# A change to a kernel

A Trainium2 kernel in raw Bass. Each change is traced through the code before it is run; then its result is given, and at the end why.

## The inputs

From the reference program:

~~~python
D_MODEL = 1024
BATCH = 1
SEQ = 256
DEPTH = 1
HEAD_DIM = 64
SWA_HEADS = 8
SWA_KV_HEADS = 2
SWA_WINDOW = 128
SWA_BLOCK = 128
MOBA_HEADS = 8
MOBA_BLOCK = 256
MOBA_TOPK = 3
MOBA_Q_CHUNK = 16
N_EXPERTS = 64
TOP_K = 8
N_GROUPS = 8
TOPK_GROUPS = 4
EXPERT_FF = 256
SHARED_FF = 256
ROUTED_SCALE = 2.5
DISPATCH_BLOCK = 128
DEEPNORM_ALPHA = (2.0 * DEPTH) ** 0.25
DEEPNORM_BETA = (8.0 * DEPTH) ** -0.25
LN_EPS = 1e-5
NEG_INF = -1e30
SWA_Q_W = SWA_HEADS * HEAD_DIM
SWA_KV_W = SWA_KV_HEADS * HEAD_DIM
MOBA_W = MOBA_HEADS * HEAD_DIM
IN_COLS = SWA_Q_W + 2 * SWA_KV_W + 3 * MOBA_W + 2 * D_MODEL
kernel_name = "hybrid_swa_moba_gated_moe_deepnorm"
F32 = jnp.float32
_drawn_inputs = setup_inputs
def setup_inputs(seed: int = 0) -> dict:
    key = jax.random.key(seed)
    ks = jax.random.split(key, 18)
    D, L, E, F = D_MODEL, DEPTH, N_EXPERTS, EXPERT_FF
    nrm = jax.random.normal
    col_scale = np.ones((IN_COLS,), np.float32)
    va0 = SWA_Q_W + SWA_KV_W
    col_scale[va0:va0 + SWA_KV_W] = DEEPNORM_BETA
    vb0 = SWA_Q_W + 2 * SWA_KV_W + 2 * MOBA_W
    col_scale[vb0:vb0 + MOBA_W] = DEEPNORM_BETA
    return {
        "x": nrm(ks[0], (BATCH, SEQ, D), F32),
        "w_in": nrm(ks[1], (L, D, IN_COLS), F32) * (D ** -0.5) * jnp.asarray(col_scale),
        "swa_sinks": nrm(ks[2], (L, SWA_HEADS), F32) * 0.5,
        "w_branch_swa": nrm(ks[3], (L, SWA_Q_W, D), F32) * (SWA_Q_W ** -0.5) * DEEPNORM_BETA,
        "w_branch_moba": nrm(ks[4], (L, MOBA_W, D), F32) * (MOBA_W ** -0.5) * DEEPNORM_BETA,
        "w_out": nrm(ks[5], (L, D, D), F32) * (D ** -0.5) * DEEPNORM_BETA,
        "ln1_g": 1.0 + 0.05 * nrm(ks[6], (L, D), F32),
        "ln1_b": 0.02 * nrm(ks[7], (L, D), F32),
        "w_router": nrm(ks[8], (L, D, E), F32) * (D ** -0.5),
        "router_bias": 0.01 * nrm(ks[9], (L, E), F32),
        "w_exp_gate": nrm(ks[10], (L, E, D, F), F32) * (D ** -0.5) * DEEPNORM_BETA,
        "w_exp_up": nrm(ks[11], (L, E, D, F), F32) * (D ** -0.5) * DEEPNORM_BETA,
        "w_exp_down": nrm(ks[12], (L, E, F, D), F32) * (F ** -0.5) * DEEPNORM_BETA,
        "w_sh_gate": nrm(ks[13], (L, D, SHARED_FF), F32) * (D ** -0.5) * DEEPNORM_BETA,
        "w_sh_up": nrm(ks[14], (L, D, SHARED_FF), F32) * (D ** -0.5) * DEEPNORM_BETA,
        "w_sh_down": nrm(ks[15], (L, SHARED_FF, D), F32) * (SHARED_FF ** -0.5) * DEEPNORM_BETA,
        "ln2_g": 1.0 + 0.05 * nrm(ks[16], (L, D), F32),
        "ln2_b": 0.02 * nrm(ks[17], (L, D), F32),
    }
def setup_inputs(seed=0):
    import zlib
    import numpy as np
    out = dict(_drawn_inputs(seed))
    spreads = {}
    factors = {'swa_sinks': 8.0, 'router_bias': 2.677, 'ln2_b': 2.881}
    for name, (base, spread) in spreads.items():
        noise = np.random.default_rng([zlib.crc32(name.encode()), seed]).standard_normal(out[name].shape)
        drawn = base * np.exp(spread * noise) if base else spread * noise
        out[name] = __import__('jax').numpy.asarray(drawn.astype(out[name].dtype))
    for name, factor in factors.items():
        out[name] = (out[name] * factor).astype(out[name].dtype)
    return out
~~~

## The kernel

This version passes the check below. Parts that the changes do not touch are left out, as marked.

~~~python
from contextlib import ExitStack
import concourse.bass as bass
from concourse import mybir
F32 = mybir.dt.float32
F32R = mybir.dt.float32r
BF16 = mybir.dt.bfloat16
I32 = mybir.dt.int32
ALU = mybir.AluOpType
ACT = mybir.ActivationFunctionType
AX_X = mybir.AxisListType.X
P = 128
SEQ = 256
TILES = SEQ // P
D = 1024
KC = D // P
HEAD_DIM = 64
SWA_HEADS = 8
MOBA_HEADS = 8
N_EXPERTS = 64
# ... lines 20 to 25 left out
LN_EPS = 1e-5
NEG_INF = -1e30
BIG = 3e38
# ... lines 29 to 34 stand in the diff
W_UP = KC * FF
W_DOWN = 2 * KC * FF
SLOTS = 64
PAIRS = N_EXPERTS // 2
ROUNDS = SEQ // SLOTS
# ... lines 40 to 45 stand in the diff
ATT_SCALE = HEAD_DIM ** -0.5
QKV_UNITS = 16
GATE_UNITS = 2 * D // P
UNITS = QKV_UNITS + GATE_UNITS
def heads_of(pair):
    if pair < SWA_PAIRS:
# ... lines 52 to 58 left out
def block_program(nc, x, w_in, swa_sinks, w_branch_swa, w_branch_moba, w_out, ln1_g, ln1_b, w_router, router_bias,
                  w_exp_gate, w_exp_up, w_exp_down, w_sh_gate, w_sh_up, w_sh_down, ln2_g, ln2_b, out):
    with ExitStack() as ctx:
        def sem(name):
            return ctx.enter_context(nc.semaphore(name))
# ... lines 64 to 70 stand in the diff
        def at(name, offset, shape, dt=F32):
            n = mybir.dt.size(dt)
            for s in shape:
                n *= s
            assert sbuf_base + 4 * offset + n <= sbuf_end, name
            return nc.alloc_sbuf_tensor_at(name, [P, *shape], dt, offset=sbuf_base + 4 * offset)
        ring = at("ring", ring_at, [RING, SLOT])
        h_sb = at("h_sb", h_at, [TILES, D])
        ident = at("ident", const_at, [P])
        before = at("before", const_at + 128, [P], BF16)
# ... lines 81 to 86 stand in the diff
        q_moba = at("q_moba", work_at + 1024, [4, SEQ])
        k_swa = at("k_swa", work_at + 2048, [SEQ])[:, :]
        v_swa = at("v_swa", work_at + 2304, [TILES, P])[:, :, :]
        k_moba = at("k_moba", work_at + 2560, [4, SEQ])
        v_moba = at("v_moba", work_at + 3584, [TILES, 512])
        prob = at("prob", work_at + 4608, [2, 2, 384])
        hT = at("hT", work_at + 6144, [KC, SEQ])
        dist_swa = at("dist_swa", work_at + 8192, [384])
        dist_moba = at("dist_moba", work_at + 8576, [384])
        ln1_gb = at("ln1_gb", work_at + 2560, [2, D])
        sh_silu = at("sh_silu", work_at + 3072, [2, SEQ])
        sh_hidT = at("sh_hidT", work_at + 3584, [2, SEQ])
# ... lines 99 to 109 left out
        def piece(base, at, shape):
            n = 1
            for s in shape:
                n *= s
            v = base[:, at:at + n]
            if len(shape) == 2:
                v = v.rearrange("p (a b) -> p a b", b=shape[1])
            if len(shape) == 3:
                v = v.rearrange("p (a b c) -> p a b c", b=shape[1], c=shape[2])
            return v
# ... lines 120 to 140 left out
        masked = piece(tables, 768, (TILES, N_EXPERTS))
        expert_top = piece(tables, 896, (TILES, 8))
        expert_marked = piece(tables, 912, (TILES, N_EXPERTS))
        weight_sum = piece(tables, 1040, (TILES, 1))
        weight_inv = piece(tables, 1042, (TILES, 1))
# ... lines 146 to 164 stand in the diff
        branch_in = [sem("branch_swa_in"), sem("branch_moba_in")]
        w_out_in = [sem("w_out_in0"), sem("w_out_in1")]
        shared_in, sinks_in, router_in, bias_in = sem("shared_in"), sem("sinks_in"), sem("router_in"), sem("bias_in")
        ln1_in, ln2_in = sem("ln1_in"), sem("ln2_in")
# ... lines 169 to 175 stand in the diff
        scores_done, biased_done, max_done, exp_done = sem("scores_done"), sem("biased_done"), sem("max_done"), sem("exp_done")
# ... lines 177 to 183 stand in the diff
        shared_gu, shared_silu, shared_hid, shared_done = sem("shared_gu"), sem("shared_silu"), sem("shared_hid"), sem("shared_done")
        choose_ready, choose_w_ready = sem("choose_ready"), sem("choose_w_ready")
        gather_lo, gather_hi, xg_lo, xg_hi = sem("gather_lo"), sem("gather_hi"), sem("xg_lo"), sem("xg_hi")
        gate_up_done, silu_done, hid_ready = sem("gate_up_done"), sem("silu_done"), sem("hid_ready")
        turned, turned_ready = sem("turned"), sem("turned_ready")
        down_lo, down_hi, y_top_ready, y_ready = sem("down_lo"), sem("down_hi"), sem("y_top_ready"), sem("y_ready")
        choice_ready, part_ready, rem_ready = sem("choice_ready"), sem("part_ready"), sem("rem_ready")
        moe_done, round_ready = sem("moe_done"), sem("round_ready")
        R_LO, R_HI, R_GU, R_T = bank[0], bank[1], bank[2], bank[3]
        acc = [bank[4], bank[5], bank[6], bank[7]]
        w_out_bank = [bank[0], bank[1], bank[6], bank[7]]
        def static_zero(*counts):
            return all(isinstance(c, int) for c in counts) and sum(counts) == 0
# ... lines 197 to 202 left out
        def slot_down(s):
            return ring[:, s, W_DOWN:SLOT].rearrange("p (c n) -> p c n", c=FF // P)
        def chunk_view(c):
            w = min(CHUNK, IN_COLS - c * CHUNK)
            return ring[:, c, 0:KC * w].rearrange("p (k n) -> p k n", k=KC), w
        block = ctx.enter_context(nc.Block())
        PER_ROUND = [len(range(s, PAIRS, UNROLL)) for s in range(UNROLL)]
        def unit_outputs():
# ... lines 211 to 222 stand in the diff
                    res.append((k_moba[:, u - 10, :], b[:, 0:SEQ]))
# ... lines 224 to 244 stand in the diff
                sp.dma_start(b0[64 * i:64 * i + 64], w_branch_swa[0, 256 * i:256 * i + 256].rearrange("(c p) n -> p c n", p=64)).then_inc(branch_in[0], 16)
            sp.wait_ge(proj_done, 12)
            sp.dma_start(ring[:, 1, 0:4 * D].rearrange("p (c n) -> p c n", c=4),
                         w_branch_moba[0].rearrange("(c p) n -> p c n", p=P)).then_inc(branch_in[1], 16)
            w_out_v = w_out[0].rearrange("(k p) n -> p k n", p=P)
            sp.wait_ge(proj_done, QKV_UNITS)
            sp.dma_start(ring[:, 2, :].rearrange("p (k n) -> p k n", k=6), w_out_v[:, 0:6]).then_inc(w_out_in[0], 16)
            sp.wait_ge(proj_done, QKV_UNITS + 6)
            sp.dma_start(ring[:, 3, 0:2 * D].rearrange("p (k n) -> p k n", k=2), w_out_v[:, 6:8]).then_inc(w_out_in[1], 16)
            sp.wait_ge(proj_done, QKV_UNITS + 12)
            sp.dma_start(slot_gate(4), w_sh_gate[0].rearrange("(k p) f -> p k f", p=P)).then_inc(shared_in, 16)
            sp.dma_start(slot_up(4), w_sh_up[0].rearrange("(k p) f -> p k f", p=P)).then_inc(shared_in, 16)
            sp.dma_start(slot_down(4), w_sh_down[0].rearrange("(c p) n -> p c n", p=P)).then_inc(shared_in, 16)
            sp.wait_ge(att_ready, HEAD_PAIRS)
            sp.wait_ge(proj_done, UNITS)
            for i, v in enumerate((ln1_g, ln1_b)):
                sp.dma_start(ln1_gb[:, i, :], v[0:1, :].partition_broadcast(P)).then_inc(ln1_in, 16)
            load_expert(5, 5)
            sp.wait_ge(branch_done, KC)
            for e in (0, 1):
                load_expert(e, e)
# ... lines 266 to 273 stand in the diff
                    for j in range(UNROLL):
                        load_pair(it * UNROLL + j, j, rnd)
                for q in range(LOADS_PEELED + turns * UNROLL, PAIRS):
                    load_pair(q, q % UNROLL, rnd)
            load_rest(0)
            sp.wait_ge(over_ready, 1)
            more = sp.value_load(over[0:1, 0:1], min_val=0, max_val=1)
            with sp.If(more == 1):
                with sp.Fori(1, ROUNDS) as rnd:
                    sp.wait_ge(down_hi, rnd * PAIRS)
                    for q in range(LOADS_PEELED):
                        for i in range(2):
                            load_expert(2 * q + i, 2 * q + i)
                    load_rest(rnd)
                sp.wait_ge(down_hi, ROUNDS * PAIRS)
            sp.wait_ge(down_hi, PAIRS - 2)
# ... lines 290 to 296 stand in the diff
        def _(pool):
            n = 0
# ... lines 299 to 306 stand in the diff
            for dist in (dist_swa, dist_moba):
                step(pool.iota(dist[:, 0:256], [[1, 256]], base=-P, channel_multiplier=-1, allow_small_or_imprecise_dtypes=True))
                step(pool.iota(dist[:, 256:384], [[1, P]], base=0, channel_multiplier=-1, allow_small_or_imprecise_dtypes=True))
# ... lines 310 to 315 left out
            step(pool.memset(ones[:, :], 1.0))
            step(pool.affine_select(out=before[:, :], in_=ones[:, :], compare_op=ALU.is_gt, fill=0.0,
                                    base=0, pattern=[[1, P]], channel_multiplier=-1))
# ... lines 319 to 330 stand in the diff
                    pool.wait_ge(part_ready, 2)
                    pool.tensor_tensor(h_part[2][:, :, :], h_rem, h_part[1][:, :, :], ALU.subtract).then_inc(part_ready, 1)
        @block.scalar
# ... lines 334 to 339 stand in the diff
                act.activation(hT[:, 0:4, t * P:(t + 1) * P], bank[4 + 2 * t][:, :].rearrange("p (k n) -> p k n", k=4),
                               ACT.Copy).then_inc(xT_act, 1)
            units = unit_outputs()
            for u in range(0, QKV_UNITS, 2):
                act.wait_ge(proj_done, u + 1)
                act.activation(units[u][0], units[u][1], ACT.Copy).then_inc(proj_act, 1)
            act.wait_ge(sinks_in, 16)
            for pr in range(HEAD_PAIRS):
# ... lines 348 to 358 left out
                for g in (2 * pr, 2 * pr + 1):
                    act.wait_ge(proj_done, QKV_UNITS + g + 1)
                    act.activation(gates[:, g, :], bank[g % 2][:, 0:SEQ], ACT.Exp, scale=-1.0).then_inc(proj_act, 1)
                for h in range(2):
                    act.wait_ge(prob_turned, 2 * pr + h + 1)
# ... lines 364 to 383 stand in the diff
                           ACT.Exp, scale=-1.0).then_inc(logit_exp, 1)
            act.wait_ge(rem_ready, 1)
            act.activation(h_part[1][:, :, :], h_rem, ACT.Copy).then_inc(part_ready, 1)
            for c in range(2):
                act.wait_ge(shared_gu, c + 1)
                act.activation(sh_silu[:, c, :], bank[4 + 2 * c][:, 0:SEQ], ACT.Silu).then_inc(shared_silu, 1)
            def take_lo(n, rnd):
                act.wait_ge(gather_lo, rnd * PAIRS + n + 1)
                act.activation(xg[:, 0:4, :], R_LO[:, :].rearrange("p (k n) -> p k n", k=4), ACT.Copy).then_inc(xg_lo, 1)
            def take_turned(p, j, rnd, what):
# ... lines 394 to 396 left out
                if "choice" in what:
                    if not static_zero(p + 1, rnd):
                        act.wait_ge(choice_ready, rnd * PAIRS + p + 1)
                    last = act.activation(choice_wT[:, :], R_T[:, 256:512], ACT.Copy, accum_out=place_weight[(j + 1) % UNROLL])
                last.then_inc(turned_ready, 1)
            def pair(p, j, rnd, last):
                act.wait_ge(gate_up_done, rnd * PAIRS + p + 1)
# ... lines 404 to 409 stand in the diff
                for half, (b, done) in enumerate(((R_LO, down_lo), (R_HI, down_hi))):
                    act.wait_ge(done, rnd * PAIRS + p + 1)
                    act.activation(y_top[:, 512 * half:512 * half + 512], b[:, :], ACT.Copy).then_inc(y_top_ready, 1)
            def all_pairs(rnd):
# ... lines 414 to 416 left out
                with act.Fori(0, (PAIRS - 2) // UNROLL) as it:
                    for i in range(UNROLL):
                        pair(it * UNROLL + (1 + i), (1 + i) % UNROLL, rnd, False)
                pair(PAIRS - 1, (PAIRS - 1) % UNROLL, rnd, True)
            all_pairs(0)
            more = act.value_load(over[0:1, 0:1], min_val=0, max_val=1)
# ... lines 423 to 429 stand in the diff
            def step(ins):
                nonlocal n
                n += 1
                ins.then_inc(dve_step, 1)
                dve.wait_ge(dve_step, n)
            for t in range(TILES):
                dve.wait_ge(x_turned, 2 * t + 2)
                dve.tensor_copy(hT[:, 4:8, t * P:(t + 1) * P],
                                bank[5 + 2 * t][:, :].rearrange("p (k n) -> p k n", k=4)).then_inc(xT_dve, 1)
# ... lines 439 to 444 left out
            dve.wait_ge(const_ready, 2)
            def take_att(pr):
                att = q_swa[:, pr, :] if pr < SWA_PAIRS else q_moba[:, pr - SWA_PAIRS, :]
                dve.wait_ge(pv_done, pr + 1)
                dve.tensor_copy(att, bank[4][:, 0:SEQ]).then_inc(att_ready, 1)
            parts = (slice(0, 256), slice(256, 384))
            for pr in range(HEAD_PAIRS):
                dist = dist_swa if pr < SWA_PAIRS else dist_moba
                for h, (slope, head) in enumerate(heads_of(pr)):
# ... lines 454 to 458 left out
                    dve.scalar_tensor_tensor(out=p_ap, in0=dist[:, :], scalar=SLOPES[slope] / ATT_SCALE,
                                             in1=bank[2 + h][:, 0:384], op0=ALU.mult, op1=ALU.add).then_inc(biased_done, 1)
# ... lines 461 to 464 left out
                    if pr < SWA_PAIRS:
                        dve.tensor_scalar(neg_max[:, i, :], row_max[:, i, :], sinks8[:, head:head + 1], -ATT_SCALE,
                                          ALU.max, ALU.mult).then_inc(max_done, 1)
                    else:
                        dve.tensor_scalar(neg_max[:, i, :], row_max[:, i, :], -ATT_SCALE, None, ALU.mult).then_inc(max_done, 1)
                if pr >= 1:
                    take_att(pr - 1)
                for h in range(2):
                    i = 2 * pr + h
                    dve.wait_ge(exp_done, i + 1)
                    if pr < SWA_PAIRS:
                        step(dve.tensor_tensor(row_sum[:, i, :], row_sum[:, i, :], sink_exp[:, i, :], ALU.add))
                    step(dve.reciprocal(inv_sum[:, i, :], row_sum[:, i, :]))
                    for part, cols in enumerate(parts):
# ... lines 479 to 489 stand in the diff
                    g = gates[:, KC * b + j, :]
# ... lines 491 to 498 stand in the diff
                                                        in1=banks[2 * t + half][:, :], op0=ALU.mult, op1=ALU.add)
                    step(last)
                    for half in range(2):
# ... lines 502 to 526 stand in the diff
            dve.wait_ge(bias_in, 16)
            step(dve.tensor_tensor(biased, score, bias_r.unsqueeze(1).to_broadcast([P, TILES, N_EXPERTS]), ALU.add))
            groups = biased.rearrange("p t (g e) -> p (t g) e", e=PER_GROUP)
# ... lines 530 to 566 left out
            for c in range(2):
                dve.wait_ge(shared_silu, c + 1)
                dve.tensor_tensor(sh_hidT[:, c, :], sh_silu[:, c, :], bank[5 + 2 * c][:, 0:SEQ], ALU.mult).then_inc(shared_hid, 1)
# ... lines 570 to 576 left out
            dve.wait_ge(const_ready, 2)
# ... lines 578 to 582 left out
            def weigh(q, j, rnd):
                shape = [P, TILES, 2, SLOTS]
                dve.wait_ge(choose_ready, rnd * (PAIRS + 1) + q + 1)
                dve.tensor_tensor(choose_w[j][:, :, :].rearrange("p t (e s) -> p t e s", e=2),
                                  weight[:, :, bass.ds(2 * q, 2)].unsqueeze(3).to_broadcast(shape),
                                  choose[j][:, :, :].rearrange("p t (e s) -> p t e s", e=2), ALU.mult).then_inc(choose_w_ready, 1)
# ... lines 589 to 594 left out
            def pair(p, j, rnd, last):
# ... lines 596 to 600 left out
                dve.scalar_tensor_tensor(out=hid[:, :], in0=silu_sb[:, :], scalar=place_weight[j], in1=R_GU[:, FF:2 * FF],
                                         op0=ALU.mult, op1=ALU.mult).then_inc(hid_ready, 1)
# ... lines 603 to 606 left out
                for half, b in enumerate((R_LO, R_HI)):
                    cols = slice(512 * half, 512 * half + 512)
                    dve.wait_ge(y_top_ready, 2 * (rnd * PAIRS + p) + half + 1)
                    dve.tensor_tensor(y_rest[:, cols], b[:, :], y_top[:, cols].bitcast(F32), ALU.subtract).then_inc(y_ready, 1)
# ... lines 611 to 624 left out
            with dve.If(more == 1):
                with dve.Fori(1, ROUNDS) as rnd:
                    dve.wait_ge(turned, rnd * (PAIRS + 1))
# ... lines 628 to 635 stand in the diff
                for t in range(TILES):
                    for g in range(2):
                        for kk in range(4):
                            k = 4 * g + kk
                            last = pe.transpose(banks[2 * t + g][:, kk * P:(kk + 1) * P], h_sb[:, t, k * P:(k + 1) * P], ident[:, :])
                        last.then_inc(done, 1)
            pe.wait_ge(const_ready, 1)
            for t in range(TILES):
                pe.wait_ge(x_in[t], 16)
            turn([bank[4], bank[5], bank[6], bank[7]], x_turned)
            pe.wait_ge(xT_act, 2)
            pe.wait_ge(xT_dve, 2)
            def project(u):
                b = bank[u % 2]
# ... lines 650 to 656 stand in the diff
                            last = pe.matmul(b[:, t * P:(t + 1) * P], hT[:, k, t * P:(t + 1) * P], w[:, k, 640:768],
                                             start=(k == 0), stop=(k == KC - 1))
                elif u in (14, 15):
                    w, _ = chunk_view(2)
                    t = u - 14
                    for k in range(KC):
# ... lines 663 to 681 stand in the diff
                            last = pe.matmul(b[:, 0:SEQ], w[:, k, off:off + P], hT[:, k, :],
                                             start=(k == 0), stop=(k == KC - 1))
# ... lines 684 to 686 left out
            def score(pr):
                q = q_swa[:, pr, :] if pr < SWA_PAIRS else q_moba[:, pr - SWA_PAIRS, :]
                k = k_swa if pr < SWA_PAIRS else k_moba[:, pr - SWA_PAIRS, :]
                for h in range(2):
# ... lines 691 to 694 left out
                    pe.matmul(bank[2 + h][:, 256:384], q[rows, 0:P], k[rows, 0:P], start=True, stop=True).then_inc(scores_done, 1)
# ... lines 696 to 703 left out
            def times_v(pr):
                pe.wait_ge(probT_ready, 2 * pr + 2)
                if pr >= 1:
                    pe.wait_ge(att_ready, pr)
# ... lines 708 to 725 left out
            times_v(HEAD_PAIRS - 1)
            w_swa = ring[:, 0, 0:4 * D].rearrange("p (c n) -> p c n", c=4)
# ... lines 728 to 750 stand in the diff
                if j == 1:
# ... lines 752 to 771 stand in the diff
                                     start=(k == 0), stop=(k == KC - 1))
            last.then_inc(logits_done, 1)
            pe.wait_ge(shared_in, 48)
            for c in range(2):
# ... lines 776 to 779 left out
                last.then_inc(shared_gu, 1)
            pe.wait_ge(const_ready, 2)
            pe.wait_ge(chosen_ready, 1)
            cols = [slice(i * N_EXPERTS, (i + 1) * N_EXPERTS) for i in range(3)]
            pe.matmul(bank[3][:, cols[0]], before[:, :], chosen[:, 0, :], start=True, stop=True)
            pe.matmul(bank[3][:, cols[1]], ones[:, :], chosen[:, 0, :], start=True, stop=False)
# ... lines 786 to 799 stand in the diff
                    for kk in range(4):
                        k = 4 * g + kk
# ... lines 802 to 805 left out
                    last.then_inc(done, 1)
            def turn_choice(q, j, rnd):
                pe.wait_ge(choose_w_ready, rnd * (PAIRS + 1) + q + 1)
# ... lines 809 to 821 stand in the diff
                    pe.wait_ge(gate_up_in[2 * j + i], fill * 32)
                for k in range(KC):
                    for i in range(2):
# ... lines 825 to 830 stand in the diff
                    gather(p + 1, (j + 1) % UNROLL, rnd)
                    turn_choice(p + 1, (j + 1) % UNROLL, rnd)
                pe.wait_ge(hid_ready, rnd * PAIRS + p + 1)
                for c in range(FF // P):
                    last = pe.transpose(R_T[:, c * P:(c + 1) * P], hid[:, c * P:(c + 1) * P], ident[:, :])
# ... lines 836 to 845 left out
                for i in range(2):
                    pe.wait_ge(down_in[2 * j + i], fill * 16)
                for half, (b, done) in enumerate(((R_LO, down_lo), (R_HI, down_hi))):
# ... lines 849 to 853 left out
                    last.then_inc(done, 1)
# ... lines 855 to 871 left out
            with pe.If(more == 1):
                with pe.Fori(1, ROUNDS) as rnd:
                    pe.wait_ge(y_ready, 2 * rnd * PAIRS)
                    scatter((PAIRS - 1) % UNROLL)
# ... lines 876 to 882 stand in the diff
    import numpy as np
    import concourse.bacc as bacc
# ... lines 885 to 887 left out
    for name in _INS:
        a = np.ascontiguousarray(inputs[name])
        arrays[f"in_{name}_dram"] = a
        args.append(nc.dram_tensor(f"in_{name}_dram", a.shape, mybir.dt.from_np(a.dtype), kind="ExternalInput").ap())
# ... lines 892 to 895 left out
~~~

## The check

Each version is built for the chip and then run in the instruction-level simulator with its race detector on. The run must end, and the outputs must be finite and agree with the reference within bounds. A version can fail by a data race, a semaphore race, a deadlock, NaN or inf, wrong values, a read of memory that it has not written, or a refusal by the build. The simulator fills memory that was never written with NaN and refuses most reads of bytes that still belong to an earlier tile.

## Change 1, to the kernel above

~~~diff
--- before.py
+++ after.py
@@ -29,6 +29,7 @@
 IN_COLS = 4352
 CHUNK = 768
 N_CHUNKS = -(-IN_COLS // CHUNK)
+K_COL = 512
 GATE_COL = 2304
 RING = 6
 SLOT = 3 * KC * FF
@@ -40,6 +41,7 @@
 UNROLL = RING // 2
 LOADS_PEELED = UNROLL
 EXTRA = 2
+LN_DVE_COLS, LN_POOL_COLS = slice(0, 640), slice(640, D)
 SWA_PAIRS = SWA_HEADS // 2
 HEAD_PAIRS = (SWA_HEADS + MOBA_HEADS) // 2
 SLOPES = [2.0 ** (-8.0 * (i + 1) / (SWA_HEADS + MOBA_HEADS)) for i in range(SWA_HEADS + MOBA_HEADS)]
@@ -64,7 +66,7 @@
         bank = [ctx.enter_context(nc.psum_tensor(f"bank{i}", [P, 512], F32)) for i in range(8)]
         ring_at, h_at = 0, RING * SLOT
         const_at = h_at + TILES * D
-        gates_at = const_at + 832
+        gates_at = const_at + 896
         work_at = gates_at + GATE_UNITS * SEQ
         sbuf_base = -(-nc.sbuf_base // 32) * 32
         sbuf_end = nc.sbuf_usable_end
@@ -81,6 +83,7 @@
         ones = at("ones", const_at + 192, [P], BF16)
         place_ids = at("place_ids", const_at + 256, [SLOTS])
         wr_sb = at("wr_sb", const_at + 320, [KC, N_EXPERTS])
+        bias_r = at("bias_r", const_at + 832, [N_EXPERTS])[:, :]
         gates = at("gates", gates_at, [GATE_UNITS, SEQ])
         tables = at("tables", gates_at, [GATE_UNITS * SEQ])
         q_swa = at("q_swa", work_at, [4, SEQ])
@@ -146,19 +149,18 @@
         most = piece(tables, 1044, (1,))
         over_f = piece(tables, 1045, (1,))
         over = piece(tables, 1046, (1,)).bitcast(I32)
-        ln_stats = piece(tables, 1048, (TILES, 12))
-        ln_mv = piece(tables, 1072, (TILES, 2))
-        ln_rstd = piece(tables, 1076, (TILES, 1))
-        ln_shift = piece(tables, 1078, (TILES, 1))
-        ln_var = piece(tables, 1080, (TILES, 1))
-        ln_root = piece(tables, 1082, (TILES, 1))
         masked_sum = piece(tables, 1088, (TILES, N_EXPERTS))
-        bias_r = piece(tables, 1216, (N_EXPERTS,))
         chosen = piece(tables, 1280, (TILES * N_EXPERTS // 2,)).bitcast(BF16).rearrange("p (t e) -> p t e", t=TILES)
         weight = piece(tables, 1408, (TILES, W66))
         place = piece(tables, 1544, (TILES, W66))
         place_weight = [piece(tables, 1680 + 2 * i, (1,)) for i in range(3)]
         h_rem = piece(tables, 1792, (TILES, D))
+        ln_stats = piece(tables, 3840, (TILES, 12))
+        ln_mv = piece(tables, 3864, (TILES, 2))
+        ln_rstd = piece(tables, 3868, (TILES, 1))
+        ln_var = piece(tables, 3870, (TILES, 1))
+        ln_root = piece(tables, 3872, (TILES, 1))
+        unused = piece(tables, 3874, (1,))
         ln2_gb = piece(ring[:, RING - 2, :], 0, (2, D))
         x_in = [sem(f"x_in{t}") for t in range(TILES)]
         w_in_in = [sem(f"w_in_in{c}") for c in range(N_CHUNKS)]
@@ -169,7 +171,7 @@
         gate_up_in = [sem(f"gate_up_in{s}") for s in range(RING)]
         down_in = [sem(f"down_in{s}") for s in range(RING)]
         out_done = sem("out_done")
-        const_step, const_ready = sem("const_step"), sem("const_ready")
+        pool_step, const_ready = sem("pool_step"), sem("const_ready")
         dve_step, act_step = sem("dve_step"), sem("act_step")
         x_turned, xT_act, xT_dve = sem("x_turned"), sem("xT_act"), sem("xT_dve")
         proj_done, proj_act, proj_dve = sem("proj_done"), sem("proj_act"), sem("proj_dve")
@@ -177,7 +179,8 @@
         prob_ready, prob_turned, probT_ready = sem("prob_ready"), sem("prob_turned"), sem("probT_ready")
         pv_done, att_ready = sem("pv_done"), sem("att_ready")
         branch_done, mix_ready, w_out_done = sem("branch_done"), sem("mix_ready"), sem("w_out_done")
-        ln_var_ready, ln_root_ready, ln_stat, ln_norm, ln_gain, ln_ready = sem("ln_var_ready"), sem("ln_root_ready"), sem("ln_stat"), sem("ln_norm"), sem("ln_gain"), sem("ln_ready")
+        ln_var_ready, ln_root_ready, ln_rstd_ready = sem("ln_var_ready"), sem("ln_root_ready"), sem("ln_rstd_ready")
+        ln_dve, ln_pool = sem("ln_dve"), sem("ln_pool")
         h_turned, hT_act, hT_dve = sem("h_turned"), sem("hT_act"), sem("hT_dve")
         logits_done, logit_exp = sem("logits_done"), sem("logit_exp")
         chosen_ready, lines_done, over_ready = sem("chosen_ready"), sem("lines_done"), sem("over_ready")
@@ -211,12 +214,12 @@
             res = []
             for u in range(QKV_UNITS):
                 b = bank[u % 2]
-                if u < 4:
-                    res.append((q_swa[:, u, :], b[:, 0:SEQ]))
-                elif u == 4:
+                if u == 0:
                     res.append((k_swa, b[:, 0:SEQ]))
-                elif u == 5:
+                elif u == 1:
                     res.append((v_swa, b[:, 0:SEQ].rearrange("p (t n) -> p t n", t=TILES)))
+                elif u < 6:
+                    res.append((q_swa[:, u - 2, :], b[:, 0:SEQ]))
                 elif u < 10:
                     res.append((q_moba[:, u - 6, :], b[:, 0:SEQ]))
                 elif u < 14:
@@ -224,21 +227,43 @@
                 else:
                     res.append((v_moba[:, u - 14, :], b[:, :]))
             return res
+        def normalise(eng, step, l, t, gb, loaded, cols):
+            n = l * TILES + t + 1
+            v = h_sb[:, t, cols]
+            eng.wait_ge(ln_var_ready, n)
+            if t == 0:
+                eng.wait_ge(loaded, 32)
+            step(eng.scalar_tensor_tensor(out=v, in0=v, scalar=ln_mv[:, t, 0:1], in1=gb[:, 0, cols],
+                                          op0=ALU.subtract, op1=ALU.mult))
+            eng.wait_ge(ln_rstd_ready, n)
+            eng.scalar_tensor_tensor(out=v, in0=v, scalar=ln_rstd[:, t, :], in1=gb[:, 1, cols],
+                                     op0=ALU.mult, op1=ALU.add).then_inc(ln_dve if cols is LN_DVE_COLS else ln_pool, 1)
         @block.sync
         def _(sp):
-            def load_expert(e, slot):
+            def load_gate_up(e, slot):
                 sp.dma_start(slot_gate(slot), w_exp_gate[0, e].rearrange("(k p) f -> p k f", p=P)).then_inc(gate_up_in[slot], 16)
                 sp.dma_start(slot_up(slot), w_exp_up[0, e].rearrange("(k p) f -> p k f", p=P)).then_inc(gate_up_in[slot], 16)
+            def load_down(e, slot):
                 sp.dma_start(slot_down(slot), w_exp_down[0, e].rearrange("(c p) n -> p c n", p=P)).then_inc(down_in[slot], 16)
+            def load_expert(e, slot):
+                load_gate_up(e, slot)
+                load_down(e, slot)
             def load_pair(q, j, rnd):
+                sp.wait_ge(gate_up_done, rnd * PAIRS + q - (UNROLL - 1))
+                for i in range(2):
+                    load_gate_up(2 * q + i, 2 * j + i)
                 sp.wait_ge(down_hi, rnd * PAIRS + q - (UNROLL - 1))
                 for i in range(2):
-                    load_expert(2 * q + i, 2 * j + i)
+                    load_down(2 * q + i, 2 * j + i)
             sp.dma_start(h_sb[:, 0, :], x[0, 0:P, :]).then_inc(x_in[0], 16)
             w_in_v = w_in[0].rearrange("(k p) n -> p k n", p=P)
             for c in range(N_CHUNKS):
                 v, w = chunk_view(c)
-                sp.dma_start(v, w_in_v[:, :, c * CHUNK:c * CHUNK + w]).then_inc(w_in_in[c], 16)
+                if c == 0:
+                    for cols in (slice(K_COL, w), slice(0, K_COL)):
+                        sp.dma_start(v[:, :, cols], w_in_v[:, :, cols]).then_inc(w_in_in[c], 16)
+                else:
+                    sp.dma_start(v, w_in_v[:, :, c * CHUNK:c * CHUNK + w]).then_inc(w_in_in[c], 16)
             sp.wait_ge(proj_done, 6)
             b0 = ring[:, 0, 0:4 * D].rearrange("p (c n) -> p c n", c=4)
             for i in range(2):
@@ -266,8 +291,8 @@
             sp.wait_ge(w_out_done, 2)
             for e in (2, 3):
                 load_expert(e, e)
-            sp.wait_ge(shared_done, 1)
-            load_expert(4, 4)
+            sp.wait_ge(shared_gu, 2)
+            load_gate_up(4, 4)
             def load_rest(rnd):
                 turns = (PAIRS - LOADS_PEELED) // UNROLL
                 with sp.Fori(1, 1 + turns) as it:
@@ -290,7 +315,8 @@
             for i, v in enumerate((ln2_g, ln2_b)):
                 sp.dma_start(ln2_gb[:, i, :], v[0:1, :].partition_broadcast(P)).then_inc(ln2_in, 16)
             for t in range(TILES):
-                sp.wait_ge(ln_ready, TILES + t + 1)
+                sp.wait_ge(ln_dve, TILES + t + 1)
+                sp.wait_ge(ln_pool, TILES + t + 1)
                 sp.dma_start(out[0, t * P:(t + 1) * P, :], h_sb[:, t, :]).then_inc(out_done, 16)
             sp.wait_ge(out_done, 16 * TILES)
         @block.gpsimd
@@ -299,8 +325,8 @@
             def step(ins):
                 nonlocal n
                 n += 1
-                ins.then_inc(const_step, 1)
-                pool.wait_ge(const_step, n)
+                ins.then_inc(pool_step, 1)
+                pool.wait_ge(pool_step, n)
             step(pool.memset(ident[:, :], 0.0))
             pool.affine_select(out=ident[:, :], in_=ident[:, :], compare_op=ALU.not_equal, fill=1.0,
                                base=0, pattern=[[-1, P]], channel_multiplier=1).then_inc(const_ready, 1)
@@ -319,12 +345,9 @@
             pool.iota(place_ids[:, :], [[1, SLOTS]], base=1, channel_multiplier=0,
                       allow_small_or_imprecise_dtypes=True).then_inc(const_ready, 1)
             for l, (gb, loaded) in enumerate(((ln1_gb, ln1_in), (ln2_gb, ln2_in))):
-                pool.wait_ge(loaded, 32)
                 for t in range(TILES):
-                    pool.wait_ge(ln_gain, l * TILES + t + 1)
-                    pool.tensor_tensor(h_sb[:, t, :], h_sb[:, t, :], gb[:, 1, :], ALU.add).then_inc(ln_ready, 1)
+                    normalise(pool, step, l, t, gb, loaded, LN_POOL_COLS)
                 if l == 0:
-                    pool.wait_ge(ln_ready, TILES)
                     pool.wait_ge(part_ready, 1)
                     pool.tensor_tensor(h_rem, h_sb[:, :, :], h_part[0][:, :, :], ALU.subtract).then_inc(rem_ready, 1)
                     pool.wait_ge(rem_ready, 1)
@@ -334,6 +357,7 @@
         def _(act):
             act.dma_start(h_sb[:, 1, :], x[0, P:2 * P, :]).then_inc(x_in[1], 16)
             act.dma_start(sinks, swa_sinks[0:1, :].partition_broadcast(P)).then_inc(sinks_in, 16)
+            act.dma_start(bias_r, router_bias[0:1, :].partition_broadcast(P)).then_inc(bias_in, 16)
             act.dma_start(wr_sb[:, :, :], w_router[0].rearrange("(k p) e -> p k e", p=P)).then_inc(router_in, 16)
             for t in range(TILES):
                 act.wait_ge(x_turned, 2 * t + 1)
@@ -364,20 +388,26 @@
                     if pr >= 2:
                         act.wait_ge(pv_done, pr - 1)
                     act.activation(probT[:, pr % 2, h, :], bank[5 + h][:, 0:384], ACT.Copy).then_inc(probT_ready, 1)
-            def normalise(l):
-                act.wait_ge(ln_var_ready, l + 1)
-                act.activation(ln_root, ln_var, ACT.Sqrt).then_inc(ln_root_ready, 1)
-                act.wait_ge(ln_stat, l + 1)
-                for t in range(TILES):
-                    act.activation(h_sb[:, t, :], h_sb[:, t, :], ACT.Identity, bias=ln_shift[:, t, :],
-                                   scale=ln_rstd[:, t, :]).then_inc(ln_norm, 1)
-            normalise(0)
-            act.dma_start(bias_r, router_bias[0:1, :].partition_broadcast(P)).then_inc(bias_in, 16)
-            for t in range(TILES):
-                act.wait_ge(h_turned, 2 * t + 1)
-                act.activation(hT[:, 0:4, t * P:(t + 1) * P], bank[2 + 2 * t][:, :].rearrange("p (k n) -> p k n", k=4),
-                               ACT.Copy).then_inc(hT_act, 1)
-            act.wait_ge(ln_ready, TILES)
+            def load_table(function):
+                act.activation(unused, ident[:, 0:1], function)
+            def root(l, t):
+                act.wait_ge(ln_var_ready, l * TILES + t + 1)
+                act.activation(ln_root[:, t, :], ln_var[:, t, :], ACT.Sqrt).then_inc(ln_root_ready, 1)
+            def take_turned_h(t, g):
+                act.wait_ge(h_turned, 2 * t + g + 1)
+                act.activation(hT[:, 4 * g:4 * g + 4, t * P:(t + 1) * P],
+                               bank[2 + 2 * t + g][:, :].rearrange("p (k n) -> p k n", k=4), ACT.Copy).then_inc(hT_act, 1)
+            act.wait_ge(mix_ready, KC)
+            act.wait_ge(const_ready, 1)
+            load_table(ACT.Sqrt)
+            root(0, 0)
+            take_turned_h(0, 0)
+            take_turned_h(0, 1)
+            root(0, 1)
+            load_table(ACT.Exp)
+            take_turned_h(1, 0)
+            act.wait_ge(ln_dve, TILES)
+            act.wait_ge(ln_pool, TILES)
             act.activation(h_part[0][:, :, :], h_sb[:, :, :], ACT.Copy).then_inc(part_ready, 1)
             act.wait_ge(logits_done, 1)
             act.activation(r_exp, bank[0][:, 0:2 * P].rearrange("p (t e) -> p t e", t=TILES)[:, :, 0:N_EXPERTS],
@@ -404,6 +434,9 @@
                 if not static_zero(p, rnd):
                     act.wait_ge(hid_ready, rnd * PAIRS + p)
                 act.activation(silu_sb[:, :], R_GU[:, 0:FF], ACT.Silu).then_inc(silu_done, 1)
+                if static_zero(p, rnd):
+                    act.wait_ge(shared_done, 1)
+                    act.dma_start(slot_down(4), w_exp_down[0, 4].rearrange("(c p) n -> p c n", p=P)).then_inc(down_in[4], 16)
                 if not last:
                     take_lo(p + 1, rnd)
                 take_turned(p, j, rnd, "hidden" if last else "hidden and choice")
@@ -423,7 +456,9 @@
             with act.If(more == 1):
                 with act.Fori(1, ROUNDS) as rnd:
                     all_pairs(rnd)
-            normalise(1)
+            load_table(ACT.Sqrt)
+            for t in range(TILES):
+                root(1, t)
         @block.vector
         def _(dve):
             n = 0
@@ -479,11 +514,12 @@
                         p_ap = prob[:, pr % 2, h, cols]
                         last = dve.tensor_scalar(p_ap, p_ap, inv_sum[:, i, part:part + 1], None, ALU.mult)
                     last.then_inc(prob_ready, 1)
+                if pr == HEAD_PAIRS - 1:
+                    take_att(pr)
                 dve.wait_ge(proj_act, QKV_UNITS // 2 + 2 * pr + 2)
                 g = gates[:, 2 * pr:2 * pr + 2, :]
                 step(dve.tensor_scalar(g, g, 1.0, None, ALU.add))
                 step(dve.reciprocal(g, g))
-            take_att(HEAD_PAIRS - 1)
             for j in range(KC):
                 dve.wait_ge(branch_done, j + 1)
                 for b in range(2):
@@ -491,8 +527,9 @@
                     last = dve.tensor_tensor(g, g, bank[2 + 2 * (j % 2) + b][:, 0:SEQ], ALU.mult)
                 step(last)
                 dve.tensor_tensor(gates[:, j, :], gates[:, j, :], gates[:, KC + j, :], ALU.add).then_inc(mix_ready, 1)
-            def layer_norm(l, gb, loaded, banks):
+            def layer_norm(l, gb, loaded, banks, banks_done):
                 for t in range(TILES):
+                    dve.wait_ge(banks_done, t + 1)
                     for half in range(2):
                         cols = slice(512 * half, 512 * half + 512)
                         last = dve.scalar_tensor_tensor(out=h_sb[:, t, cols], in0=h_sb[:, t, cols], scalar=ALPHA,
@@ -502,25 +539,17 @@
                         last = dve.bn_stats(ln_stats[:, t, 6 * half:6 * half + 6], h_sb[:, t, 512 * half:512 * half + 512])
                     step(last)
                     step(dve.bn_aggr(ln_mv[:, t, :], ln_stats[:, t, :]))
-                dve.tensor_scalar(ln_var, ln_mv[:, :, 1:2], LN_EPS, None, ALU.add).then_inc(ln_var_ready, 1)
-                dve.wait_ge(ln_root_ready, l + 1)
-                step(dve.reciprocal(ln_rstd, ln_root))
-                dve.scalar_tensor_tensor(out=ln_shift, in0=ln_mv[:, :, 0:1], scalar=-1.0, in1=ln_rstd,
-                                         op0=ALU.mult, op1=ALU.mult).then_inc(ln_stat, 1)
-                dve.wait_ge(loaded, 32)
-                for t in range(TILES):
-                    dve.wait_ge(ln_norm, l * TILES + t + 1)
-                    dve.tensor_tensor(h_sb[:, t, :], h_sb[:, t, :], gb[:, 0, :], ALU.mult).then_inc(ln_gain, 1)
-            dve.wait_ge(w_out_done, 2)
-            layer_norm(0, ln1_gb, ln1_in, w_out_bank)
+                    dve.tensor_scalar(ln_var[:, t, :], ln_mv[:, t, 1:2], LN_EPS, None, ALU.add).then_inc(ln_var_ready, 1)
+                    dve.wait_ge(ln_root_ready, l * TILES + t + 1)
+                    dve.reciprocal(ln_rstd[:, t, :], ln_root[:, t, :]).then_inc(ln_rstd_ready, 1)
+                    normalise(dve, step, l, t, gb, loaded, LN_DVE_COLS)
+            layer_norm(0, ln1_gb, ln1_in, w_out_bank, w_out_done)
             dve.memset(group_sum, -BIG)
             dve.memset(group_pick, -BIG)
             dve.memset(weight, 0.0)
             step(dve.memset(place, 0.0))
-            for t in range(TILES):
-                dve.wait_ge(h_turned, 2 * t + 2)
-                dve.tensor_copy(hT[:, 4:8, t * P:(t + 1) * P],
-                                bank[3 + 2 * t][:, :].rearrange("p (k n) -> p k n", k=4)).then_inc(hT_dve, 1)
+            dve.wait_ge(h_turned, 2 * TILES)
+            dve.tensor_copy(hT[:, 4:8, P:SEQ], bank[5][:, :].rearrange("p (k n) -> p k n", k=4)).then_inc(hT_dve, 1)
             dve.wait_ge(logit_exp, 1)
             step(dve.tensor_scalar(r_one, r_exp, 1.0, None, ALU.add))
             step(dve.reciprocal(score, r_one))
@@ -628,8 +657,7 @@
                     dve.tensor_scalar(place_ids[:, :], place_ids[:, :], float(SLOTS), None, ALU.add).then_inc(round_ready, 1)
                     dve.wait_ge(round_ready, rnd)
                     all_pairs(rnd)
-            dve.wait_ge(moe_done, 1)
-            layer_norm(1, ln2_gb, ln2_in, acc)
+            layer_norm(1, ln2_gb, ln2_in, acc, moe_done)
         @block.tensor
         def _(pe):
             def turn(banks, done):
@@ -650,7 +678,7 @@
                 if u >= 2:
                     who, count = evacuated(u - 2)
                     pe.wait_ge(proj_act if who == "act" else proj_dve, count)
-                if u == 5:
+                if u == 1:
                     w, _ = chunk_view(0)
                     for t in range(TILES):
                         for k in range(KC):
@@ -663,19 +691,19 @@
                         last = pe.matmul(b[:, :], hT[:, k, t * P:(t + 1) * P], w[:, k, 256:768],
                                          start=(k == 0), stop=(k == KC - 1))
                 else:
-                    if u < 5:
-                        col = P * u
+                    if u < 6:
+                        col = K_COL if u == 0 else 0
                     elif u < 14:
                         col = 768 + 128 * (u - 6)
                     else:
                         col = GATE_COL + P * (u - QKV_UNITS)
                     c, off = col // CHUNK, col % CHUNK
-                    pe.wait_ge(w_in_in[c], 16)
+                    pe.wait_ge(w_in_in[c], 32 if 2 <= u < 6 else 16)
                     w, _ = chunk_view(c)
                     for k in range(KC):
-                        if u < SWA_PAIRS:
+                        if 2 <= u < 6:
                             for g in range(2):
-                                col = HEAD_DIM * (SWA_PAIRS * g + u)
+                                col = HEAD_DIM * (SWA_PAIRS * g + u - 2)
                                 last = pe.matmul(b[64 * g:64 * g + 64, 0:SEQ], w[:, k, col:col + HEAD_DIM], hT[:, k, :],
                                                  start=(k == 0), stop=(k == KC - 1))
                         else:
@@ -728,23 +756,24 @@
             w_moba = ring[:, 1, 0:4 * D].rearrange("p (c n) -> p c n", c=4)
             w_o = [ring[:, 2, :].rearrange("p (k n) -> p k n", k=6)[:, k, :] for k in range(6)]
             w_o += [ring[:, 3, 0:2 * D].rearrange("p (k n) -> p k n", k=2)[:, k, :] for k in range(2)]
-            def project_out(k):
+            def project_out(k, t):
                 pe.wait_ge(mix_ready, k + 1)
-                for t in range(TILES):
-                    for half in range(2):
-                        last = pe.matmul(w_out_bank[2 * t + half][:, :], gates[:, k, t * P:(t + 1) * P],
-                                         w_o[k][:, 512 * half:512 * half + 512], start=(k == 0), stop=(k == KC - 1))
-                    if k == KC - 1:
-                        last.then_inc(w_out_done, 1)
+                for half in range(2):
+                    last = pe.matmul(w_out_bank[2 * t + half][:, :], gates[:, k, t * P:(t + 1) * P],
+                                     w_o[k][:, 512 * half:512 * half + 512], start=(k == 0), stop=(k == KC - 1))
+                if k == KC - 1:
+                    last.then_inc(w_out_done, 1)
             pe.wait_ge(branch_in[0], 32)
             pe.wait_ge(branch_in[1], 16)
-            pe.wait_ge(att_ready, HEAD_PAIRS)
+            pe.wait_ge(att_ready, HEAD_PAIRS - 1)
             pe.wait_ge(biased_done, 2 * HEAD_PAIRS)
             for j in range(KC):
                 if j >= 2:
                     pe.wait_ge(mix_ready, j - 1)
                 for b, (w, att) in enumerate(((w_swa, q_swa), (w_moba, q_moba))):
                     for c in range(4):
+                        if j == 0 and b == 1 and c == 3:
+                            pe.wait_ge(att_ready, HEAD_PAIRS)
                         last = pe.matmul(bank[2 + 2 * (j % 2) + b][:, 0:SEQ], w[:, c, j * P:(j + 1) * P], att[:, c, :],
                                          start=(c == 0), stop=(c == 3))
                 last.then_inc(branch_done, 1)
@@ -752,20 +781,24 @@
                     pe.wait_ge(w_out_in[0], 16)
                     pe.wait_ge(w_out_in[1], 16)
                     pe.wait_ge(proj_act, QKV_UNITS // 2 + GATE_UNITS)
-                if j >= 1:
-                    project_out(j - 1)
-            project_out(KC - 1)
-            for t in range(TILES):
-                pe.wait_ge(ln_ready, t + 1)
+                if 1 <= j < KC - 1:
+                    for t in range(TILES):
+                        project_out(j - 1, t)
+            for t in range(TILES):
+                project_out(KC - 2, t)
+                project_out(KC - 1, t)
+            for t in range(TILES):
                 for g in range(2):
+                    pe.wait_ge((ln_dve, ln_pool)[g], t + 1)
                     for kk in range(4):
                         k = 4 * g + kk
                         last = pe.transpose(bank[2 + 2 * t + g][:, kk * P:(kk + 1) * P], h_sb[:, t, k * P:(k + 1) * P], ident[:, :])
                     last.then_inc(h_turned, 1)
-            pe.wait_ge(hT_act, 2)
-            pe.wait_ge(hT_dve, 2)
-            pe.wait_ge(router_in, 16)
-            for t in range(TILES):
+                pe.wait_ge(hT_act, 2 + t)
+                if t == 0:
+                    pe.wait_ge(router_in, 16)
+                else:
+                    pe.wait_ge(hT_dve, 1)
                 for k in range(KC):
                     last = pe.matmul(bank[0][:, t * P:(t + 1) * P], hT[:, k, t * P:(t + 1) * P],
                                      wr_sb[:, k, :].unsqueeze(1).to_broadcast([P, 2, N_EXPERTS]),
@@ -786,14 +819,15 @@
             pe.matmul(bank[3][:, cols[1]], before[:, :], chosen[:, 1, :], start=False, stop=True)
             pe.matmul(bank[3][:, cols[2]], ones[:, :], chosen[:, 0, :], start=True, stop=False)
             pe.matmul(bank[3][:, cols[2]], ones[:, :], chosen[:, 1, :], start=False, stop=True).then_inc(lines_done, 1)
-            pe.wait_ge(shared_hid, 2)
-            for t in range(TILES):
-                for half in range(2):
-                    for c in range(2):
-                        last = pe.matmul(acc[2 * t + half][:, :], sh_hidT[:, c, t * P:(t + 1) * P],
-                                         slot_down(4)[:, c, 512 * half:512 * half + 512],
-                                         start=(c == 0), stop=(c == 1))
-            last.then_inc(shared_done, 1)
+            def shared_down():
+                pe.wait_ge(shared_hid, 2)
+                for t in range(TILES):
+                    for half in range(2):
+                        for c in range(2):
+                            last = pe.matmul(acc[2 * t + half][:, :], sh_hidT[:, c, t * P:(t + 1) * P],
+                                             slot_down(4)[:, c, 512 * half:512 * half + 512],
+                                             start=(c == 0), stop=(c == 1))
+                last.then_inc(shared_done, 1)
             def gather(q, j, rnd):
                 pe.wait_ge(choose_ready, rnd * (PAIRS + 1) + q + 1)
                 for g, (b, done) in enumerate(((R_LO, gather_lo), (R_HI, gather_hi))):
@@ -809,13 +843,14 @@
                 for t in range(TILES):
                     last = pe.transpose(R_T[:, 256 + t * P:256 + (t + 1) * P], choose_w[j][:, t, :], ident[:, :])
                 return last
-            def scatter(j):
+            def scatter(j, done=None):
                 for t in range(TILES):
                     for half in range(2):
                         for y in (y_top, y_rest):
                             last = pe.matmul(acc[2 * t + half][:, :], choiceT[j][:, t * P:(t + 1) * P],
                                              y[:, 512 * half:512 * half + 512], start=False, stop=False, skip_group_check=True)
-                return last
+                    if done is not None:
+                        last.then_inc(done, 1)
             def pair(p, turn_no, j, rnd, first, last_pair):
                 fill = rnd * PER_ROUND[j] + turn_no + 1
                 for i in range(2):
@@ -825,6 +860,8 @@
                         last = pe.matmul(R_GU[64 * i:64 * i + 64, :], xg[:, k, 64 * i:64 * i + 64],
                                          slot_gate_up(2 * j + i)[:, k, :, :], start=(k == 0), stop=(k == KC - 1))
                 last.then_inc(gate_up_done, 1)
+                if static_zero(p, rnd):
+                    shared_down()
                 if not last_pair:
                     if not first:
                         pe.wait_ge(y_ready, 2 * (rnd * PAIRS + p))
@@ -876,7 +913,7 @@
                     all_pairs(rnd)
                 pe.wait_ge(y_ready, 2 * ROUNDS * PAIRS)
             pe.wait_ge(y_ready, 2 * PAIRS)
-            scatter((PAIRS - 1) % UNROLL).then_inc(moe_done, 1)
+            scatter((PAIRS - 1) % UNROLL, moe_done)
 _INS = ["x", "w_in", "swa_sinks", "w_branch_swa", "w_branch_moba", "w_out", "ln1_g", "ln1_b", "w_router", "router_bias",
         "w_exp_gate", "w_exp_up", "w_exp_down", "w_sh_gate", "w_sh_up", "w_sh_down", "ln2_g", "ln2_b"]
 def kernel(**inputs):
~~~

### Trace

1. The diff in order, no judgement yet.
- Constants: `K_COL = 512`; `LN_DVE_COLS`/`LN_POOL_COLS` split 640/384; `gates_at` moves up 64 words; `bias_r` moves from `tables` to `const_at + 832`.
- `ln_stats`, `ln_mv`, `ln_rstd`, `ln_var`, `ln_root` move to `tables` 3840..3873; `unused` at 3874; `ln_shift` goes.
- Semaphores: `pool_step` renamed; `ln_rstd_ready`, `ln_dve`, `ln_pool` replace four others.
- Units: k is u=0, v is u=1, q is u=2..5. Shared `normalise` for DVE and Pool.
- SP: expert loads split into gate/up and down; chunk 0 of `w_in` becomes two DMAs on `w_in_in[0]`; slot 4 gate/up follows `shared_gu`.
- ACT: early bias load, table warm-ups, per-tile roots, `hT` copies, `slot_down(4)` DMA.
- DVE: earlier last `take_att`, per-tile `layer_norm`, one `hT` copy.
- PE: reordered projections, per-tile `project_out`, router matmul per tile, later `shared_down`, `moe_done` per tile.

2. Space and moved tables. Growth is 64 words, 256 bytes per partition. The visible total is 36864+2048+896+4096+8960 = 52864 words, or 211456 bytes, against about 212992 usable by the Trainium skill's SBUF page. Lines 99 to 109 and the value of `nc.sbuf_base` are not printed, so the exact end cannot be formed; the visible names fit. `bias_r` at 832..895 starts where `wr_sb` ends (320+512=832) and stops at `gates_at`.

3. Can the statistics overwrite live gates? Words 3840..4095 are `gates[:, 15, :]`. Its last reader is the DVE add for j=7, which increments `mix_ready` to 8. PE needs that before `w_out_done` reaches 1, and DVE waits for it through `banks_done`. ACT writes `unused` after `wait_ge(mix_ready, KC)`. PE still reads gates 6 and 7 for tile 1 while tile 0 normalises, but those end at word 2047. `h_rem` ends exactly at 3840. This closes.

4. Layer norm, tile 0. DVE waits `w_out_done` 1, reads banks 0 and 1, and steps through stats and aggregation; `ln_var_ready` becomes 1. ACT makes `ln_root[:, 0, :]`, then DVE makes the reciprocal and `ln_rstd_ready` is 1. Pool touches columns 640..1023 only after `ln_var_ready`, behind the stepped DVE reads; DVE owns 0..639. Each engine steps between its two passes. `ln1_in` 32 is waited for by both. All Pool operands are SBUF.

5. Turning h. For g=0 PE needs columns 0..511 and waits `ln_dve`; for g=1 it needs 512..1023, having waited `ln_dve` and then `ln_pool`. ACT copies banks 2 and 3, giving `hT_act` 2; the router matmul for t=0 writes bank 0, which DVE finished with before `ln_dve` 1. For t=1 `hT_act` 3 and `hT_dve` 1 cover banks 4 and 5. Could ACT and PE block each other? `root(0, 1)` needs only DVE after `w_out_done` 2, which PE issues before the transposes. No cycle.

6. Removed waits. Pool's `ln_ready` wait is gone, but `part_ready` 1 comes from an ACT copy after both `ln_dve` and `ln_pool` reach 2, so `h_rem` reads settled data. `sh_silu` overlaps `ln1_gb`; its write follows `shared_gu`, which follows PE's waits on both normalisation semaphores at 2. Closed.

7. Expert ring. For q=3, `gate_up_done >= 1` means pair 0's gate/up matmuls ended, so refilling gate/up of slots 0 and 1 is ordered; down still waits `down_hi` 1. For slot 4, `shared_gu` 2 frees gate/up. ACT waits `shared_done` 1 before overwriting its down part; PE issues `shared_down` right after pair 0's gate/up matmuls, so that wait is met. `shared_hid` 2 has freed banks 4..7, and scatter follows. At the end `moe_done` 1 releases banks 4 and 5 while PE writes 6 and 7.

8. Attention tail. The early `take_att(7)` waits `pv_done` 8; PE reaches it needing `probT_ready`, whose `prob_ready` increments precede. PE starts branch j=0 at `att_ready` 7 and waits 8 before the c=3 MoBA chunk, the only one holding pair 7. Bank 4 is next written at j=1, after that wait.

9. Input projection. SP issues, with no wait between:
`for cols in (slice(K_COL, w), slice(0, K_COL)): sp.dma_start(v[:, :, cols], w_in_v[:, :, cols]).then_inc(w_in_in[c], 16)`.
The first carries columns 512..767, the second 0..511. Both raise `w_in_in[0]`, to a final 32. PE then waits `pe.wait_ge(w_in_in[c], 32 if 2 <= u < 6 else 16)`. For u=2..5, 32 is the full count and is sound. For u=0 the wait is 16, and the matmul reads columns 512..639; u=1 adds no wait and reads 640..767.

10. Does 16 mean that the first DMA landed? The Trainium skill's DMA page says a DMA's increment arrives as separate +1 writes from up to 16 engines, that completion on one issuing queue is not FIFO, and that two in-flight DMAs sharing one semaphore can satisfy a partial threshold together. For example, 12 engines finish the first transfer and four of those also finish their share of the second: the value is 16 while four engines' partitions of columns 512..767 are unwritten. Does another line order it? PE's earlier waits are on `const_ready`, `x_in`, `xT_act` and `xT_dve`, none tied to either weight DMA, and SP waits on nothing between them.

11. Do other shared counts have the same shape? `branch_in[0]` waits 32 of 32, `shared_in` 48 of 48, `ln1_in` 32 of 32, `gate_up_in` a full `fill * 32` with the next fill gated by `gate_up_done`. `down_in[4]` gets its first 16 from ACT and its next behind `down_hi`. Only `w_in_in[0]` is waited for part-way with two contributors in flight.

12. Weighing. The 16-wait for u=0 can be met by increments of either DMA, on every run of the program, and it comes early, before any layer-norm code. Its consequence would be a read of unlanded weights, but the ambiguous wait is itself what a semaphore check reports. The unseen end of SBUF stays a small refusal risk. The forecast is a semaphore race on `w_in_in[0]`, with a pass left possible only if same-queue DMAs are treated as completing in order.

Verdict before the run: it fails with a semaphore race (chance of passing: 22 in 100).

### Result

The version was refused by the build.

~~~text
ValueError: I-432: Engine Pool is invalid for TensorScalarPtr instruction. Must be DVE. A scalar_tensor_tensor runs only on the Vector engine (DVE), and the compiler refuses the program. Use nc.vector.scalar_tensor_tensor
  line 930, in kernel: block_program(nc, *args, out)
  line 322, in block_program: @block.gpsimd
  line 349, in _: normalise(pool, step, l, t, gb, loaded, LN_POOL_COLS)
  line 236, in normalise: step(eng.scalar_tensor_tensor(out=v, in0=v, scalar=ln_mv[:, t, 0:1], in1=gb[:, 0, cols],
~~~

## Trying a fix

The build refuses `eng.scalar_tensor_tensor` in `normalise`: I-432 says that Pool cannot take TensorScalarPtr. Lines 349 and 236 of the message are the `pool` call and its first pass. Change 1 set it off by giving Pool columns 640..1023 through a helper written with a Vector-only instruction, and the second pass has the same slip; no trace step found it. A repair must keep the column split and use instructions that Pool accepts. `pool.tensor_tensor` is already used for `h_rem`, so each fused pass becomes two such operations, with the mean and `ln_rstd` broadcast over 384 columns. The refusal also hides what steps 9 and 10 traced: two unordered DMAs raise `w_in_in[0]`, and u=0 waits for 16. The columns from `K_COL` onward need their own count; that is mended here too.

~~~diff
--- before.py
+++ after.py
@@ -165,4 +165,5 @@
         x_in = [sem(f"x_in{t}") for t in range(TILES)]
         w_in_in = [sem(f"w_in_in{c}") for c in range(N_CHUNKS)]
+        kv_in = sem("kv_in")
         branch_in = [sem("branch_swa_in"), sem("branch_moba_in")]
         w_out_in = [sem("w_out_in0"), sem("w_out_in1")]
@@ -234,9 +235,17 @@
             if t == 0:
                 eng.wait_ge(loaded, 32)
-            step(eng.scalar_tensor_tensor(out=v, in0=v, scalar=ln_mv[:, t, 0:1], in1=gb[:, 0, cols],
-                                          op0=ALU.subtract, op1=ALU.mult))
-            eng.wait_ge(ln_rstd_ready, n)
-            eng.scalar_tensor_tensor(out=v, in0=v, scalar=ln_rstd[:, t, :], in1=gb[:, 1, cols],
-                                     op0=ALU.mult, op1=ALU.add).then_inc(ln_dve if cols is LN_DVE_COLS else ln_pool, 1)
+            if cols is LN_DVE_COLS:
+                step(eng.scalar_tensor_tensor(out=v, in0=v, scalar=ln_mv[:, t, 0:1], in1=gb[:, 0, cols],
+                                              op0=ALU.subtract, op1=ALU.mult))
+                eng.wait_ge(ln_rstd_ready, n)
+                eng.scalar_tensor_tensor(out=v, in0=v, scalar=ln_rstd[:, t, :], in1=gb[:, 1, cols],
+                                         op0=ALU.mult, op1=ALU.add).then_inc(ln_dve, 1)
+            else:
+                shape = [P, cols.stop - cols.start]
+                step(eng.tensor_tensor(v, v, ln_mv[:, t, 0:1].to_broadcast(shape), ALU.subtract))
+                step(eng.tensor_tensor(v, v, gb[:, 0, cols], ALU.mult))
+                eng.wait_ge(ln_rstd_ready, n)
+                step(eng.tensor_tensor(v, v, ln_rstd[:, t, :].to_broadcast(shape), ALU.mult))
+                eng.tensor_tensor(v, v, gb[:, 1, cols], ALU.add).then_inc(ln_pool, 1)
         @block.sync
         def _(sp):
@@ -261,6 +270,6 @@
                 v, w = chunk_view(c)
                 if c == 0:
-                    for cols in (slice(K_COL, w), slice(0, K_COL)):
-                        sp.dma_start(v[:, :, cols], w_in_v[:, :, cols]).then_inc(w_in_in[c], 16)
+                    for cols, loaded in ((slice(K_COL, w), kv_in), (slice(0, K_COL), w_in_in[c])):
+                        sp.dma_start(v[:, :, cols], w_in_v[:, :, cols]).then_inc(loaded, 16)
                 else:
                     sp.dma_start(v, w_in_v[:, :, c * CHUNK:c * CHUNK + w]).then_inc(w_in_in[c], 16)
@@ -699,5 +708,5 @@
                         col = GATE_COL + P * (u - QKV_UNITS)
                     c, off = col // CHUNK, col % CHUNK
-                    pe.wait_ge(w_in_in[c], 32 if 2 <= u < 6 else 16)
+                    pe.wait_ge(kv_in if u == 0 else w_in_in[c], 16)
                     w, _ = chunk_view(c)
                     for k in range(KC):
~~~

Pool now issues only `tensor_tensor`, on SBUF operands, with a step between dependent passes and `ln_pool` still raised once per tile. `kv_in` and `w_in_in[0]` each count one DMA, so a wait for 16 means that its columns landed; u=1 follows the wait of u=0. SBUF does not grow, and one semaphore is added. Remaining risks are the one-column broadcast on Pool, the unprinted SBUF total and a further fault in this large change; a pass is likelier. Chance of passing: 77 in 100.

The patched version passed the check.

The patched version passed, so Pool takes `tensor_tensor` with a one-column broadcast; it was not run on a chip. The patch cures the refusal and keeps the 640/384 column split and the order of the two DMAs. It gives up the fused passes on Pool, which in `normalise` now issues four `tensor_tensor` instructions per tile; "Pool now issues only `tensor_tensor`" holds for that helper alone, since Pool's `memset`, `iota` and `affine_select` instructions stay. No run tested the `kv_in` hunks alone, so the pass does not show that the check would have reported a race there.

## Why change 1 failed

The message supplies the rule: `scalar_tensor_tensor` runs only on the Vector engine. Before the change, Pool's normalisation loop held only `tensor_tensor` instructions, the bias add and, for `l == 0`, two subtractions; ACT did the centring and scaling, and DVE the gain. The call with `ln_rstd` is the same operation on the same engine, so the rule covers it too, although the build stopped at the first.

On a chip. The build refuses this version, so no program exists and nothing reaches a chip.

The trace in hindsight. Step 4 went wrong. It closed with "All Pool operands are SBUF", which checks memory but not the operation. The printed code gave a reason to ask: Pool's printed instructions were `memset`, `iota`, `affine_select` and `tensor_tensor`, every earlier printed `scalar_tensor_tensor` was on `dve`, and the new helper passed `pool` as `eng`.

Steps 9 and 10 named a second hazard, the wait for 16 on `w_in_in[0]` with two DMAs in flight. No run shows it as a fault, since the build stopped first and the patched version counts the first DMA alone on `kv_in`. The Trainium skill's DMA page supports the concern. Step 12 ranked that race first, although a build refusal is met before any run.

To carry over. When a helper takes the engine as an argument, check each operation it issues against each engine passed in; that a call's operands lie in SBUF does not show that Pool accepts the operation.
